# A change to a kernel

A Trainium2 kernel in raw Bass. Each change is traced through the code before it is run; then its result is given, and at the end why.

## The inputs

From the reference program:

~~~python
D_MODEL = 2048
BATCH = 1
SEQ = 256
DEPTH = 1
CHUNK = 64
N_MIXERS = 4
CONV_KERNEL = 31
LN_EPS = 1e-5
RWKV_HEAD_DIM = 64
RWKV_HEADS = D_MODEL // RWKV_HEAD_DIM
DECAY_LORA = 96
AAA_LORA = 96
GATE_LORA = 256
GN_EPS = 64e-5
SHORT_KERNEL = 3
FOX_HEAD_DIM = 128
FOX_HEADS = D_MODEL // FOX_HEAD_DIM
Q_BLOCK = 128
D_FF = 4 * D_MODEL
RMS_EPS = 1e-6
HEAD_DIM = 128
N_GDN_HEADS = 8
N_MOBA_HEADS = 8
GDN_WIDTH = N_GDN_HEADS * HEAD_DIM
MOBA_WIDTH = N_MOBA_HEADS * HEAD_DIM
MIX_WIDTH = GDN_WIDTH + MOBA_WIDTH
IN_PROJ_WIDTH = 4 * GDN_WIDTH + 2 * N_GDN_HEADS + 3 * MOBA_WIDTH
GDN_CONV = 4
GDN_CHUNK = 64
MOBA_BLOCK = 256
MOBA_TOPK = 3
MOBA_Q_CHUNK = 64
REL_BUCKETS = 32
REL_MAX_DIST = 128
MEM_LEN = 256
N_XATTN_HEADS = 4
XATTN_WIDTH = N_XATTN_HEADS * HEAD_DIM
D_FF_2 = 5632
FFN_CONV = 3
EPS = 1e-6
NEG = -1e30
_drawn_inputs = setup_inputs
def setup_inputs(seed=0):
    out = dict(first_inputs(seed))
    for name, value in second_inputs(seed + 1).items():
        if name != "x":
            out[name + "_2"] = value
    return out
def setup_inputs(seed=0):
    import zlib
    import numpy as np
    out = dict(_drawn_inputs(seed))
    spreads = {}
    factors = {'norm1_g': 3.925,
     'norm2_g': 2.963,
     'cc_b_in': 3.185,
     'cc_ln_g': 3.297,
     'cc_ln_b': 3.362,
     'mix_norm_g_2': 3.254,
     'gdn_norm_g_2': 8.0,
     'moba_norm_g_2': 4.376,
     'xattn_norm_g_2': 8.0,
     'mem_norm_g_2': 8.0,
     'ffn_norm_g_2': 12.363,
     'ffn_conv_b_2': 18.167,
     'final_norm_g_2': 7.895}
    for name, (base, spread) in spreads.items():
        noise = np.random.default_rng([zlib.crc32(name.encode()), seed]).standard_normal(out[name].shape)
        drawn = base * np.exp(spread * noise) if base else spread * noise
        out[name] = __import__('jax').numpy.asarray(drawn.astype(out[name].dtype))
    for name, factor in factors.items():
        out[name] = (out[name] * factor).astype(out[name].dtype)
    return out
~~~

## The kernel

This version passes the check below. Parts that the changes do not touch are left out, as marked.

~~~python
from contextlib import ExitStack
import numpy as np
import concourse.bass as bass
from concourse import mybir
F32 = mybir.dt.float32
F32R = mybir.dt.float32r
ALU = mybir.AluOpType
ACT = mybir.ActivationFunctionType
AX = mybir.AxisListType
P = 128
T = 256
TT = T // P
D = 2048
KT = D // P
COLS = 512
CT = COLS // P
PAIR = COLS // 2
PT = PAIR // P
SLOT_K = 2
DFF = 8192
MLP_CHUNK = 1024
DFF2 = 5632
CONV_K = 31
GDN_K = 4
FFN_K = 3
HD = 128
NG = 8
NM = 8
NX = 4
CHUNK = 64
NCH = T // CHUNK
GW = NG * HD
NEG = -1e30
RAW = 4
SPLIT = 4
BUCKETS = 32
TURN_AFTER = 7
N_MLP = DFF // MLP_CHUNK
N_FFN = DFF2 // COLS
def rel_buckets(distance):
    max_exact = BUCKETS // 2
    nf = np.maximum(distance, 1).astype(np.float32)
    large = max_exact + (np.log(nf / np.float32(max_exact)) / np.float32(np.log(128 / max_exact))
# ... lines 44 to 50 stand in the diff
    i, j = np.arange(P)[:, None], np.arange(P)[None, :]
# ... lines 52 to 57 stand in the diff
    }
    out = {k: v.astype(np.float32) for k, v in out.items()}
    out["causal_neg"] = np.where(same & (i >= j), 0, NEG).astype(np.float32)
    i, j = i[:BLOCK], j[:, :BLOCK]
    blocks = [i == j]
    for n in range(1, 6):
        m = ((i >> n) == (j >> n)) & (((i >> (n - 1)) & 1) == 1) & (((j >> (n - 1)) & 1) == 0)
        blocks += [m, m.T] if n == 1 else [m.T]
    blocks = np.concatenate(blocks + [np.zeros((BLOCK, BLOCK), bool)], axis=1).astype(np.float32)
    for n in range(2):
        out[f"blocks_{n + 1}"] = np.tile(blocks[:, n * P:(n + 1) * P], (P // BLOCK, 1))
    return np.stack([out[k] for k in MASKS], axis=1)
def bucket_rows():
    distance = 255 - np.arange(BIAS_W)
    hot = (rel_buckets(np.maximum(distance, 0))[None, :] == np.arange(BUCKETS)[:, None]).astype(np.float32)
    neg = np.where(distance >= 0, 0, NEG).astype(np.float32)
    return hot, np.broadcast_to(neg, (NM, BIAS_W)).copy()
VECTORS = [("norm1_g", 16), ("norm2_g", 16), ("cc_b_in", 32), ("cc_dw_b", 16), ("cc_ln_g", 16),
           ("cc_ln_b", 16), ("cc_b_out", 16), ("final_g", 16), ("mix_norm_g_2", 16), ("gdn_norm_g_2", 1),
           ("moba_norm_g_2", 1), ("xattn_norm_g_2", 16), ("mem_norm_g_2", 16), ("ffn_norm_g_2", 16),
           ("ffn_conv_b_2", 44), ("final_norm_g_2", 16)]
FILTERS = [("cc_dw", 16, CONV_K), ("gdn_conv_w_2", 24, GDN_K), ("ffn_conv_w_2", 44, FFN_K)]
def columns():
    at, n = {}, 0
    for name, tiles in VECTORS:
        at[name] = n
        n += tiles
    for name, tiles, taps in FILTERS:
        at[name] = n
        n += tiles * taps
    return at, n
COL, N_COLS = columns()
class Signal:
    def __init__(self, handle, step=1):
        self.handle, self.step, self.count, self.values, self.rehearsing = handle, step, 0, {}, True
    def mark(self, *key):
        self.count += self.step
        if key:
            self.values[key] = self.count
        return self.handle, self.step
    def note(self, *key):
        self.values[key] = self.count
    def at(self, *key):
        if self.rehearsing:
            return self.handle, self.values.get(key, 1)
        return self.handle, self.values[key]
    def last(self):
        return self.handle, self.count
class Ring:
    def __init__(self, buffers):
        self.buffers, self.n, self.holder, self.place, self.given = buffers, 0, {}, {}, {}
    def take(self, *key):
        i = self.n % len(self.buffers)
        self.n += 1
        before = self.holder.get(i)
        self.holder[i], self.place[key] = key, i
        return self.buffers[i], self.given.get(before, [])
    def at(self, *key):
        return self.buffers[self.place.get(key, 0)]
# ... lines 117 to 170 left out
EARLY = KT // SLOT_K * 2
WARM = 5
WIDE_K = SLOT_K * COLS // PAIR
class Kernel:
    def __init__(self, nc, stack, dram):
        self.nc, self.stack, self.dram = nc, stack, dram
        self.signals = []
        self.pe_done, self.act_done, self.dve_done, self.pool_done = (
            self.new_signal(n) for n in ("pe_done", "act_done", "dve_done", "pool_done"))
        self.w_landed = [self.new_signal(f"w_landed{i}", 16) for i in range(RAW)]
        self.x_landed = [self.new_signal(f"x_landed{n}", 16) for n in range(KT // PT)]
        self.mem_landed = [self.new_signal(f"mem_landed{g}", 16) for g in range(CT)]
        self.w_early = [self.new_signal(f"w_early{i}", 16) for i in range(SPLIT)]
        self.landed = {n: self.new_signal(f"{n}_landed", 16) for n in (
            "masks", "columns", "more masks", "filters", "one_hot", "bias_neg", "rel_bias", "w_ba", "heads", "bias")}
        self.bias_stored, self.x_stored = self.new_signal("bias_stored", 16), self.new_signal("x_stored", 16)
        self.buffers()
        self.plan()
        self.rings = [self.acc, self.bank, self.sq, self.tmp, self.gate, self.glu, self.ffn_pad, self.ffn_gate] = [
            Ring(b) for b in (self.acc_buf, self.bank_buf, self.sq_buf, self.tmp_buf, self.gate_buf, self.glu_buf,
                              self.ffn_pad_buf, self.ffn_gate_buf)]
        self.rewind()
    def new_signal(self, name, step=1):
        self.signals.append(Signal(self.stack.enter_context(self.nc.semaphore(name)), step))
        return self.signals[-1]
    def sbuf(self, name, shape, dt=F32, stack=None):
        return (stack or self.stack).enter_context(self.nc.sbuf_tensor(name, shape, dt))[:]
    def psum(self, name, shape):
        return self.stack.enter_context(self.nc.psum_tensor(name, shape, F32))[:]
    def col(self, name, i, n=1):
        return self.cols[:, COL[name] + i:COL[name] + i + n]
    def m(self, name):
        return self.mask[:, MASKS.index(name), :]
    def block_mask(self, name):
        n = BLOCK_MASKS.index(name)
        at = n * BLOCK % P
        return self.m(f"blocks_{n * BLOCK // P + 1}")[:, at:at + BLOCK]
    def buffers(self):
        self.x = self.sbuf("x_residual", [P, KT, T])
        with ExitStack() as early:
            self.normed = self.sbuf("h_plain", [P, KT, T], F32, early)
        self.h = side_by_side(self.sbuf("h_operand", [P, KT, 2, T], F32R))
        self.mem_k = self.sbuf("mem_k", [P, NX, T])
        self.mem_v = self.sbuf("mem_v", [P, TT, NX * HD])
        self.w_raw = [self.sbuf(f"w_raw{i}", [P, SLOT_K, COLS]) for i in range(RAW)]
        with ExitStack() as early:
            self.mem_in = self.sbuf("mem_in", [P, KT, T], F32, early)
        self.w_hi = [self.sbuf(f"w_hi{i}", [P, SLOT_K, COLS], F32R) for i in range(SPLIT)]
        with ExitStack() as early:
            self.w_first = [self.sbuf(f"w_first{i}", [P, SLOT_K, COLS], F32, early) for i in range(SPLIT)]
        self.w_lo = [self.sbuf(f"w_lo{i}", [P, SLOT_K, COLS], F32R) for i in range(SPLIT)]
        self.sq_buf = [self.sbuf("squares", [P, CT, T])]
        self.tmp_buf = [self.sbuf(f"scratch{i}", [P, CT, T]) for i in range(2)]
        self.square_sum = [b.rearrange("p k t -> p (k t)") for b in self.tmp_buf]
        rows = self.sbuf("rows", [P, 2, T])
        self.row = {norm: rows[:, i % 2, :] for i, norm in enumerate(NORMS)}
        self.double_gain = self.sbuf("double_gain", [P, KT])
        self.mask = self.sbuf("masks", [P, len(MASKS), P])
        self.cols = self.sbuf("feature_columns", [P, N_COLS])
        self.eps = self.sbuf("epsilons", [P, 3])
        self.acc_buf = [self.psum(f"product{i}", [P, 2 * 512]) for i in range(2)]
        self.bank_buf = [self.psum(f"small{i}", [P, 512]) for i in range(4)]
        with ExitStack() as first:
            sb = lambda name, shape, dt=F32: self.sbuf(name, shape, dt, first)
            with ExitStack() as early:
                self.mem_scaled, self.squares = (self.sbuf(n, [P, KT, T], F32, early) for n in ("mem_scaled", "first_squares"))
            with ExitStack() as early:
                self.sbuf("below_conv_hi", [P, KT, T], F32R, early)
                conv_hi = self.sbuf("conv_hi", [P, KT, T], F32R, early)
            hidden = sb("mlp_hidden", [P, KT, 2, T], F32R)
            self.u = sb("conv_out", [P, KT, T])
            self.gate_buf = [sb(f"gate{i}", [P, PT, T]) for i in range(2)]
            self.glu_buf = [sb(f"glu{i}", [P, PT, CONV_K - 1 + T]) for i in range(3)]
            self.mean, self.mem_col = sb("mean", [P, T]), sb("mem_column", [P, TT])
            self.conv_operand = Operand(conv_hi, sb("conv_lo", [P, KT, T], F32R))
        first, second = (b.rearrange("p k t -> p (k t)") for b in self.tmp_buf)
        self.hot, self.neg, self.rel = first[0:BUCKETS, 0:BIAS_W], second[0:NM, 0:BIAS_W], second[0:BUCKETS, COLS:COLS + NM]
        self.inputs = [self.sbuf(f"heads{g}", [P, 4, CT, T]) for g in range(2)]
# ... lines 249 to 256 stand in the diff
            self.moba_small, self.moba_root = sb("moba_small", [P, NM, 3, TT]), sb("moba_root", [P, NM, TT])
            self.v_own = sb("moba_v", [P, TT, NM * HD])
            below_mid = 2 * NG + 8 * TT * NG + 3 * 2 * TT * NG + 3 * TT * NG + TT * 2 * NG + TT + NM * 3 * TT + NM * TT + TT * NM * HD
            self.work = sb("delta_work", [P, 5, TT, CT, P])
            self.state, self.ends = sb("state", [P, CT, HD]), sb("last_decay", [P, TT, 2, NG])
            self.pad = sb("conv_pad", [P, CT, GDN_K - 1 + T])
# ... lines 263 to 268 stand in the diff
        by_token = lambda x: x.rearrange("p k t -> p (k t)").rearrange("p (t h n) -> p t h n", t=TT, h=CT)
        self.v_beta = self.o = [by_token(x[:, 3]) for x in self.inputs]
        self.z_tok = [by_token(z) for z in self.z]
        self.mq, self.mk = self.q_t, self.k_t
        self.decay, self.a, self.a_t, self.u_t, self.qk_t = ([self.work[:, n, t] for t in range(TT)] for n in range(5))
        flat = lambda n: self.work[:, n].rearrange("p t h n -> p (t h n)")
        by_block = lambda x: x.rearrange("p (s t h n) -> p s t h n", t=TT, h=CT, n=BLOCK)
        self.inv_u = by_block(flat(0)[:, 0:CT * P])
        self.y = by_block(flat(0)[:, CT * P:CT * P + CT * P // 2])
        self.sums_by_row = flat(1)[:, 0:2 * T]
        self.qk_squares = [flat(n).rearrange("p (h t) -> p h t", h=CT) for n in (1, 2)]
        off = self.sq_buf[0].rearrange("p k t -> p (k t)")
        self.a_blocks, self.off = by_block(off[:, 0:CT * P]), by_block(off[:, CT * P:CT * P + CT * P // 2])
        self.kb, self.kd = (by_token(b) for b in self.tmp_buf)
        self.bias_sb = self.work[:, 0:2].rearrange("p a t h n -> p (a t h n)").rearrange("p (h j) -> p h j", h=NM)
        self.moba_e = [flat(2), flat(3), flat(4)]
        self.cross_q = self.inputs[0][:, 0]
        self.cross_e = [x.rearrange("p k t -> p (k t)") for x in (*(self.inputs[1][:, 1 + i] for i in range(3)), self.inputs[0][:, 1])]
        self.cross_small = self.inputs[1][:, 0].rearrange("p k t -> p (k t)")[:, 0:NX * 3 * TT].rearrange(
            "p (h a t) -> p h a t", h=NX, a=3)
        self.cross_col = self.inputs[1][:, 0].rearrange("p k t -> p (k t)")[:, NX * 3 * TT:NX * 3 * TT + TT]
        spare = self.inputs[1].rearrange("p a k t -> p (a k t)")
        wide = FFN_K - 1 + T
        self.ffn_pad_buf = [spare[:, i * CT * wide:(i + 1) * CT * wide].rearrange("p (k t) -> p k t", k=CT) for i in range(2)]
        self.ffn_gate_buf = [self.inputs[0][:, 2 + i] for i in range(2)]
        ct = MLP_CHUNK // P
        self.mlp_mid = [side_by_side(hidden[:, i * ct:(i + 1) * ct]) for i in range(2)]
        self.ffn_mid = [side_by_side(self.mid.both[:, i * CT:(i + 1) * CT]) for i in range(FFN_MID)]
        self.w_raw_wide, self.w_hi_wide, self.w_lo_wide = (
            [w.rearrange("p k n -> p (k n)").rearrange("p (k n) -> p k n", n=PAIR) for w in ws] for ws in (self.w_raw, self.w_hi, self.w_lo))
    def rewind(self):
        for s in self.signals:
            s.count = 0
        for r in self.rings:
            r.n, r.holder = 0, {}
        self.pe_beside, self.act_beside, self.dve_beside, self.pool_beside = (Threads() for _ in range(4))
    def plan(self):
        d = self.dram
        self.parts, self.slots, self.on_pool, self.order = [], {}, [], {}
        def product(key, name, col, pool, k0=0, n=D):
            first = len(self.parts)
            for r in range(k0, k0 + n, SLOT_K * P):
                self.parts.append([d[name][r:r + SLOT_K * P, col:col + COLS].rearrange("(k p) n -> p k n", p=P)])
            self.slots[key] = range(first, len(self.parts))
            self.on_pool += [pool and i % pool == 0 for i in self.slots[key]]
        def wide(key, name, col, k0=0, n=D, in_turn=False):
            steps, rows = [], range(k0, k0 + n, WIDE_K * P)
            for s, half in [(s, half) for s in range(len(rows)) for half in range(2)] if in_turn else [
                    (s, half) for half in range(2) for s in range(len(rows))]:
                steps.append((half, s, len(self.parts)))
                c = col + half * PAIR
                self.parts.append([d[name][rows[s]:rows[s] + WIDE_K * P, c:c + PAIR].rearrange("(k p) n -> p k n", p=P)])
                self.on_pool.append(False)
            self.order[key] = [(half, s, i, s == len(rows) - 1) for half, s, i in steps]
        for b in range(D // PAIR):
            first = len(self.parts)
            for r in range(0, D, SLOT_K * P):
# ... lines 326 to 345 left out
        for b in MOBA_BLOCKS:
            product(("moba", b), "w_in_2", 4 * GW + 2 * NG + b * COLS, 2)
        for g in range(2):
            product(("w_in", 3, g), "w_in_2", 3 * GW + g * COLS, 2)
        for half, b in W_OUT_ORDER:
            product(("w_out", half, b), "w_out_2", b * COLS, 2, half * GW, GW)
        wide(("xq",), "w_xq_2", 0)
        for b, half in XO_ORDER:
# ... lines 354 to 473 left out
    for half, s, i, last in k.order[key]:
# ... lines 475 to 498 left out
    for half, s, i, last in k.order[key]:
# ... lines 500 to 504 left out
    for half, s, i, last in k.order[key]:
# ... lines 506 to 510 left out
    for half, s, i, last in k.order[key]:
# ... lines 512 to 593 left out
def pe_total(k, pe, norm):
# ... lines 595 to 598 left out
    pe.matmul(bank[:, 0:T], k.m("ones"), k.square_sum[0][:, 0:T], start=True, stop=True).then_inc(*k.pe_done.mark("total", norm))
def act_row(k, act, norm, row_free):
# ... lines 601 to 603 left out
    act.activation(k.row[norm], k.bank.at("total", norm)[:, 0:T], ACT.Sqrt, bias=k.eps[:, 0:1], scale=1.0 / D).then_inc(
# ... lines 605 to 612 left out
        done = dve.scalar_tensor_tensor(out=out[:, t, :], in0=src[:, t, :], scalar=k.col(gain, g * CT + t), in1=k.row[norm],
                                        op0=ALU.mult, op1=ALU.mult)
# ... lines 615 to 634 left out
def dve_residual(k, dve, key, b, acc, before, bias=None):
# ... lines 636 to 641 left out
        done = dve.tensor_tensor(x, x, y, ALU.add)
# ... lines 643 to 651 left out
def act_prepare(k, act, norm, b, x, target_free, made, gain, half=None):
# ... lines 653 to 656 left out
        done = act.activation(x.hi[:, n, :], k.x[:, n, :], ACT.Copy, scale=gain_column(k, gain, n))
    done.then_inc(*k.act_done.mark("hi", norm, b, half))
    k.act_done.note("hi", norm, b)
def dve_prepare(k, dve, norm, b, gain, x, half=None):
    dve.wait_ge(*k.act_done.at("hi", norm, b, half))
    for n in tiles_of(b, half):
        done = dve.scalar_tensor_tensor(out=x.lo[:, n, :], in0=k.x[:, n, :], scalar=gain_column(k, gain, n),
                                        in1=x.hi[:, n, :].bitcast(F32), op0=ALU.mult, op1=ALU.subtract)
# ... lines 665 to 696 left out
def pool_conformer(k, pool):
    for i, v in enumerate([1e-6, 1e-5, 128e-6]):
        pool.memset(k.eps[:, i:i + 1], v).then_inc(*k.pool_done.mark("eps"))
    for buf in k.glu_buf:
        pool.memset(buf[:, :, 0:CONV_K - 1], 0.0).then_inc(*k.pool_done.mark("glu padded"))
def pe_sum_of_squares(k, pe, norm, n_before):
# ... lines 703 to 708 left out
    pe.matmul(bank[:, 0:T], k.m("ones"), k.squares[:, 0, :], start=True, stop=True).then_inc(*k.pe_done.mark("total", norm))
# ... lines 710 to 720 left out
def pe_conformer(k, pe):
# ... lines 722 to 725 left out
    def mem_column():
# ... lines 727 to 731 left out
        for t in range(TT):
            done = pe.transpose(bank[:, cut(t)], k.row["mem_norm"][:, cut(t)], k.m("identity"))
        done.then_inc(*k.pe_done.mark("mem column"))
        yield
    def bias_rows():
# ... lines 737 to 743 left out
        pe.matmul(bank[0:NM, 0:BIAS_W], k.rel, k.hot, start=True, stop=True).then_inc(*k.pe_done.mark("bias rows"))
        yield
    def add_to_mean(b):
# ... lines 747 to 749 left out
        for n in range(CT):
            t, rows = b * PT + n, slice(n * STRIP, (n + 1) * STRIP)
            done = pe.matmul(bank[rows, 0:T], k.m("ones")[:, 0:STRIP], k.u[:, t, :], start=b == 0, stop=b == D // PAIR - 2)
        if b == D // PAIR - 2:
            done.then_inc(*k.pe_done.mark("strips of mean"))
# ... lines 755 to 768 left out
    def sums_of_layer_norm():
# ... lines 770 to 774 left out
        for t in range(PT):
            done = pe.matmul(bank[:, 0:T], k.m("ones"), k.squares[:, t, :], start=t == 0, stop=t == PT - 1)
# ... lines 777 to 785 left out
    def mean():
        pe.wait_ge(*k.act_done.at("strips of mean"))
        pe.matmul(k.bank.at("mean")[:, T:2 * T], k.m("ones"), k.mean, start=True, stop=True).then_inc(*k.pe_done.mark("mean"))
# ... lines 789 to 795 left out
def act_conformer(k, act):
    d = k.dram
    act.dma_start(k.cols[:, 0:COL["cc_dw"]], d["feature_columns"][:, 0:COL["cc_dw"]]).then_inc(*k.landed["columns"].mark(0))
    act.wait_ge(*k.pool_done.at("eps"))
    act.activation(k.mem_col[:, 0:1], k.eps[:, 0:1], ACT.Sqrt).then_inc(*k.act_done.mark())
# ... lines 801 to 809 left out
    def root(norm):
        act.wait_ge(*k.pe_done.at("total", norm))
        act.activation(k.row[norm], k.bank.at("total", norm)[:, 0:T], ACT.Sqrt, bias=k.eps[:, 0:1], scale=1.0 / D).then_inc(
# ... lines 813 to 856 left out
    for b in range(D // PAIR):
# ... lines 858 to 863 left out
        if b == 6:
            act.wait_ge(*k.bias_stored.at("one row"))
            act.dma_start(d["bias_rows"][:, 1:, :], d["bias_rows"][:, 0:1, :].broadcast_to([NM, P - 1, BIAS_W])).then_inc(
# ... lines 867 to 878 left out
    act.wait_ge(*k.pe_done.at("strips of mean"))
    act.activation(k.mean, k.bank.at("mean")[:, 0:T], ACT.Copy).then_inc(*k.act_done.mark("strips of mean"))
# ... lines 881 to 888 left out
    act.activation(k.row["layer_norm"], k.bank.at("variance")[:, 0:T], ACT.Sqrt, bias=k.eps[:, 1:2], scale=1.0 / D).then_inc(
# ... lines 890 to 910 left out
def dve_conformer(k, dve):
# ... lines 912 to 925 left out
    def bias_rows():
        dve.wait_ge(*k.pe_done.at("bias rows"))
        dve.wait_ge(*k.landed["bias_neg"].at(0))
        dve.tensor_tensor(k.neg, k.neg, k.bank.at("bias rows")[0:NM, 0:BIAS_W], ALU.add).then_inc(*k.dve_done.mark("bias rows"))
# ... lines 930 to 1043 left out
        before = [k.act_done.at("squares", "norm1", b), k.x_landed[PT * b].at(0), k.x_landed[PT * b + 1].at(0)]
# ... lines 1045 to 1121 left out
        before = [k.dve_done.at("added", "w2", c - 1, b, half)] if c else [k.act_done.at("squares", "norm2", b)]
# ... lines 1123 to 1138 left out
def pe_two_norms(k, pe):
# ... lines 1140 to 1142 left out
    for n, name in enumerate(("mix_norm", "final1")):
        pe.wait_ge(*k.dve_done.at("sums", name))
        done = pe.matmul(bank[:, n * T:(n + 1) * T], k.m("ones"), k.square_sum[n][:, 0:T], start=True, stop=True)
    done.then_inc(*k.pe_done.mark("total", "mix_norm"))
    yield
def act_two_norms(k, act):
# ... lines 1149 to 1151 left out
    act.activation(r1, k.bank.at("total", "mix_norm")[:, 0:T], ACT.Sqrt, bias=k.eps[:, 0:1], scale=1.0 / D).then_inc(
        *k.act_done.mark("root", "final1"))
    act.wait_ge(*k.dve_done.at("mean of scaled squares"))
    act.activation(r2, r2, ACT.Sqrt, bias=k.eps[:, 0:1], scale=1.0 / D).then_inc(*k.act_done.mark("root", "mix_norm"))
    yield
def dve_two_norms(k, dve):
# ... lines 1158 to 1163 left out
    dve.tensor_tensor(r2, r2, r1, ALU.mult).then_inc(*k.dve_done.mark("mean of scaled squares"))
# ... lines 1165 to 1176 left out
def pe_gates(k, pe):
    n = 2 * NG
# ... lines 1179 to 1184 left out
    for t in range(TT):
        done = pe.transpose(bank[:, cut(t)], k.row["mix_norm"][:, cut(t)], k.m("identity"))
# ... lines 1187 to 1206 left out
    for t in range(TT):
        done = pe.transpose(bank[:, t * n:(t + 1) * n], k.ba_rows[:, cut(t)], k.m("identity")[0:n, 0:n])
# ... lines 1209 to 1213 left out
    bank, free = k.bank.take("sums of g")
# ... lines 1215 to 1217 left out
    for t in range(TT):
        pe.matmul(bank[:, t * NG:(t + 1) * NG], k.m("cumsum"), k.g[:, t, :], start=True, stop=True)
        pe.matmul(bank[:, (TT + t) * NG:(TT + t + 1) * NG], k.m("same_chunk"), k.g[:, t, :], start=True, stop=True)
    ends, free = k.bank.take("ends of odd chunks")
    for f in free:
        pe.wait_ge(*f)
    for odd, at in ((0, bank[:, NCH * NG:]), (1, ends)):
        r = half_of(odd)
        for t in range(TT):
            done = pe.matmul(at[:, t * NG:(t + 1) * NG], k.m("ones")[r], k.g[r, t, :], start=True, stop=True)
    done.then_inc(*k.pe_done.mark("sums of g"))
    yield
def act_gates(k, act):
    n = 2 * NG
# ... lines 1232 to 1255 left out
    act.activation(k.beta, k.ba[:, :, 0:NG], ACT.Exp, scale=-1.0).then_inc(*k.act_done.mark("beta exp"))
# ... lines 1257 to 1262 left out
    act.activation(ab, ab, ACT.Ln, bias=k.m("ones")[:, 0:1]).then_inc(*k.act_done.mark("softplus log"))
# ... lines 1264 to 1266 left out
    act.wait_ge(*k.pe_done.at("sums of g"))
    act.wait_ge(*k.dve_done.at("cum"))
    for odd, src in ((0, k.bank.at("sums of g")[:, NCH * NG:]), (1, k.bank.at("ends of odd chunks"))):
        act.activation(k.ends[:, :, odd, :], src[:, 0:TT * NG].rearrange("p (t n) -> p t n", t=TT), ACT.Exp).then_inc(
            *k.act_done.mark("ends"))
    k.bank.give(("ends of odd chunks",), k.act_done)
    act.wait_ge(*k.dve_done.at("k_decay log"))
    act.activation(k.k_decay, k.k_decay, ACT.Exp).then_inc(*k.act_done.mark("k_decay"))
    act.activation(k.grown, k.cum, ACT.Exp).then_inc(*k.act_done.mark("gates"))
    yield
def dve_gates(k, dve):
    n = 2 * NG
# ... lines 1279 to 1283 left out
    wide = lambda v: v.unsqueeze(1).broadcast_to([P, TT, NG])
# ... lines 1285 to 1287 left out
    dve.tensor_tensor(e, k.ba[:, :, NG:2 * NG], wide(k.dt_bias), ALU.add).then_inc(*k.dve_done.mark("a plus bias"))
    dve.wait_ge(*k.act_done.at("beta exp"))
    dve.tensor_scalar(k.beta, k.beta, 1.0, None, ALU.add).then_inc(*k.dve_done.mark())
    dve.wait_ge(*k.dve_done.last())
    dve.reciprocal(k.beta, k.beta).then_inc(*k.dve_done.mark("beta"))
    dve.wait_ge(*k.act_done.at("softplus log"))
# ... lines 1294 to 1301 left out
    bank = k.bank.at("sums of g")
    upto = bank[:, 0:TT * NG].rearrange("p (t n) -> p t n", t=TT)
    whole = bank[:, TT * NG:2 * TT * NG].rearrange("p (t n) -> p t n", t=TT)
    dve.wait_ge(*k.pe_done.at("sums of g"))
    dve.tensor_copy(k.cum, upto).then_inc(*k.dve_done.mark("cum"))
    dve.wait_ge(*k.act_done.at("ends"))
    dve.wait_ge(*k.dve_done.last())
    dve.tensor_tensor(k.k_decay, whole, k.cum, ALU.subtract).then_inc(*k.dve_done.mark("k_decay log"))
    k.bank.give(("sums of g",), k.dve_done)
# ... lines 1311 to 1322 left out
def pe_delta(k, pe, g):
# ... lines 1324 to 1335 left out
    bank = open_bank("sums of squares", g)
    for n, name in enumerate("qk"):
        pe.wait_ge(*k.act_done.at("squares", name, g))
        for h in heads:
            done = pe.matmul(bank[h * STRIP:(h + 1) * STRIP, n * T:(n + 1) * T], k.m("ones")[:, 0:STRIP], k.qk_squares[n][:, h, :],
                             start=True, stop=True)
    done.then_inc(*k.pe_done.mark("sums of squares", g))
    yield
    bank = open_bank("sums turned", g)
    pe.wait_ge(*k.act_done.at("rows of sums", g))
    for n in range(2 * TT):
        done = pe.transpose(bank[:, cut(n)], k.sums_by_row[:, cut(n)], k.m("identity"))
    done.then_inc(*k.pe_done.mark("sums turned", g))
    yield
    for t in range(TT):
        bank = open_bank("rows", g, t)
        pe.wait_ge(*k.dve_done.at("logs by column", g, t))
        for r in HALVES:
            done = pe.matmul(by_head(bank)[r, :, r], k.m("ones")[r, 0:CHUNK], k.u_t[t][r, :, r], start=True, stop=True)
# ... lines 1355 to 1367 left out
    for t in range(TT):
        if t:
# ... lines 1370 to 1372 left out
            for j, h, r in in_blocks:
                done = pe.matmul(bank[r, 0, j, h, :], k.a[j][r, h, r], k.m("identity")[r, r], start=True, stop=True)
            done.then_inc(*k.pe_done.mark("a turned", g))
            bank = by_block(open_bank("a across", g))
            for j, h, first, second in in_pairs:
                done = pe.matmul(bank[first, 1, j, h, :], k.a[j][second, h, first], k.m("identity")[second, second], start=True,
# ... lines 1379 to 1382 left out
        for h in heads:
            done = pe.transpose(bank[:, cut(h)], k.qk_t[t][:, h, :], k.m("identity"))
        done.then_inc(*k.pe_done.mark("qk turned", g, t))
        yield
    for t in range(TT):
        bank = open_bank("k turned", g, t)
        for h in heads:
            done = pe.transpose(bank[:, cut(h)], kt[:, h, cut(t)], k.m("identity"))
# ... lines 1391 to 1446 left out
            last_carried, last_read = a, b
        if carry:
            last_carried.then_inc(*k.pe_done.mark("carried", g, carry))
        if read:
            last_read.then_inc(*k.pe_done.mark("inter", g, read))
    def grown(c):
        t, r = c // TT, half_of(c)
        bank = open_bank("grown", g, c)
        if c:
            pe.wait_ge(*k.dve_done.at("v new", g, c))
        else:
            pe.wait_ge(*k.act_done.at("v", g, t))
        pe.wait_ge(*k.act_done.at("kd", g, t))
        for h in heads:
            done = pe.matmul(bank[:, cut(h)], k.kd[r, t, h, :], k.a[t][r, h, :], start=True, stop=True)
        done.then_inc(*k.pe_done.mark("grown", g, c))
    def intra(t):
        bank = open_bank("intra", g, t)
        pe.wait_ge(*k.dve_done.at("v new", g, 2 * t + 1))
        pe.wait_ge(*k.act_done.at("qk turned", g, t))
        for h in heads:
            done = pe.matmul(bank[:, cut(h)], k.qk_t[t][:, h, :], k.a[t][:, h, :], start=True, stop=True)
        done.then_inc(*k.pe_done.mark("intra", g, t))
    grown(0)
    yield
    from_state(1, None)
    yield
    grown(1)
    intra(0)
    yield
    from_state(2, 1)
    yield
    grown(2)
    yield
    from_state(3, 2)
    from_state(None, 3)
    yield
    intra(1)
    yield
    yield from idle(3)
def act_delta(k, act, g):
    heads = range(CT)
    hs = slice(g * CT, (g + 1) * CT)
    if g:
        act.wait_ge(*k.pe_done.at("intra", 0, 1))
        act.wait_ge(*k.dve_done.at("normed o", 0))
    for n, (name, x) in enumerate((("q", k.q_t[g]), ("k", k.k_t[g]))):
        act.wait_ge(*k.act_done.at("silu", g, n))
        act.activation(k.qk_squares[n], x, ACT.Square).then_inc(*k.act_done.mark("squares", name, g))
    yield
    act.wait_ge(*k.pe_done.at("sums of squares", g))
    act.activation(k.sums_by_row, k.bank.at("sums of squares", g), ACT.Copy).then_inc(*k.act_done.mark("rows of sums", g))
    k.bank.give(("sums of squares", g), k.act_done)
    act.wait_ge(*k.dve_done.at("g"))
    for t in range(TT):
        for h in heads:
# ... lines 1503 to 1508 stand in the diff
    act.wait_ge(*k.pe_done.at("sums turned", g))
    act.activation(k.logs[:, 0, :, hs], logs[0], ACT.Ln, bias=k.eps[:, 2:3], scale=float(HD)).then_inc(*k.act_done.mark())
    act.activation(k.logs[:, 1, :, hs], logs[1], ACT.Ln, bias=k.eps[:, 0:1]).then_inc(*k.act_done.mark("logs", g))
    k.bank.give(("sums turned", g), k.act_done)
    act.wait_ge(*k.act_done.last())
    act.activation(k.unit[:, :, :, hs], k.logs[:, :, :, hs], ACT.Exp, scale=-0.5).then_inc(*k.act_done.mark("unit", g))
    yield
    for t in range(TT):
        d = k.decay[t]
        act.wait_ge(*k.dve_done.at("decay log", g, t))
        for h in heads:
            act.activation(d[:, h, :], d[:, h, :], ACT.Exp, bias=k.cum[:, t, g * CT + h:g * CT + h + 1]).then_inc(
                *k.act_done.mark("decay", g, t))
    yield
    yield
    yield
    for t in range(TT):
        if t:
            act.wait_ge(*k.pe_done.at("a turned", g))
            act.activation(k.a_blocks[:, 0], by_block(k.bank.at("a turned", g))[:, 0], ACT.Copy).then_inc(
                *k.act_done.mark("a turned", g))
            k.bank.give(("a turned", g), k.act_done)
            act.wait_ge(*k.pe_done.at("a across", g))
            act.activation(k.a_blocks[:, 1], by_block(k.bank.at("a across", g))[:, 1], ACT.Copy).then_inc(
                *k.act_done.mark("a across", g))
            k.bank.give(("a across", g), k.act_done)
        act.wait_ge(*k.pe_done.at("qk turned", g, t))
        act.activation(k.qk_t[t], by_head(k.bank.at("qk turned", g, t)), ACT.Copy).then_inc(*k.act_done.mark("qk turned", g, t))
        k.bank.give(("qk turned", g, t), k.act_done)
        yield
    for t in range(TT):
        bank = k.bank.at("k turned", g, t)
        act.wait_ge(*k.pe_done.at("k turned", g, t))
        act.wait_ge(*k.dve_done.at("factors", g))
        for h in heads:
            c = g * CT + h
            act.activation(k.kb[:, t, h, :], bank[:, cut(h)], ACT.Copy, scale=k.beta_decay[:, t, c:c + 1]).then_inc(
                *k.act_done.mark("kb", g, t))
        for h in heads:
            c = g * CT + h
            act.activation(k.kd[:, t, h, :], bank[:, cut(h)], ACT.Copy, scale=k.k_decay[:, t, c:c + 1]).then_inc(
                *k.act_done.mark("kd", g, t))
        k.bank.give(("k turned", g, t), k.act_done)
    yield
    for n in LEVELS:
        act.wait_ge(*k.pe_done.at("y", g, n))
        if n > 2:
            act.wait_ge(*k.pe_done.at("step", g, n - 1))
        act.activation(k.y, by_block(k.bank.at("y", g, n))[:, 0:1], ACT.Copy).then_inc(*k.act_done.mark("y", g, n))
        k.bank.give(("y", g, n), k.act_done)
        yield
        yield
    for t in range(TT):
        act.wait_ge(*k.pe_done.at("v", g, t))
        act.activation(k.a[t], by_head(k.bank.at("v", g, t)), ACT.Copy).then_inc(*k.act_done.mark("v", g, t))
        k.bank.give(("v", g, t), k.act_done)
        act.wait_ge(*k.pe_done.at("w", g, t))
        act.activation(k.a_t[t], by_head(k.bank.at("w", g, t)), ACT.Copy).then_inc(*k.act_done.mark("w", g, t))
        k.bank.give(("w", g, t), k.act_done)
    yield
    def inter(t):
        bank, rows = k.bank.at("inter", g, t), slice(0, P) if t else slice(CHUNK, P)
        act.wait_ge(*k.pe_done.at("inter", g, 2 * t + 1))
        for h in heads:
            c = g * CT + h
            act.activation(k.o[g][rows, t, h, :], bank[rows, cut(h)], ACT.Copy, scale=k.grown[rows, t, c:c + 1]).then_inc(
                *k.act_done.mark("inter", g, t))
        k.bank.give(("inter", g, t), k.act_done)
    yield
    yield
    yield
    inter(0)
    yield
    yield
    inter(1)
    yield
    yield
    for t in range(TT):
        act.wait_ge(*k.dve_done.at("o", g, t))
        for h in heads:
            c = g * CT + h
            act.activation(k.decay[t][:, h, :], k.o[g][:, t, h, :], ACT.Square, accum_out=k.o_small[:, 0, t, c:c + 1]).then_inc(
                *k.act_done.mark("o squares", g))
    yield
    root = k.o_small[:, 0, :, hs]
    act.wait_ge(*k.dve_done.at("o sums", g))
    act.activation(root, root, ACT.Ln, bias=k.eps[:, 0:1], scale=1.0 / HD).then_inc(*k.act_done.mark())
    act.wait_ge(*k.act_done.last())
    act.activation(root, root, ACT.Exp, scale=-0.5).then_inc(*k.act_done.mark("o roots", g))
    yield
    yield
def dve_delta(k, dve, g):
    heads = range(CT)
    hs = slice(g * CT, (g + 1) * CT)
    yield
# ... lines 1604 to 1618 stand in the diff
    dve.tensor_tensor(k.beta_unit[:, :, hs], k.beta[:, :, hs], unit_k, ALU.mult).then_inc(*k.dve_done.mark("beta unit", g))
    dve.tensor_tensor(k.k_decay[:, :, hs], k.k_decay[:, :, hs], unit_k, ALU.mult).then_inc(*k.dve_done.mark())
    dve.wait_ge(*k.dve_done.at("beta unit", g))
    dve.tensor_tensor(k.beta_decay[:, :, hs], k.beta_unit[:, :, hs], k.grown[:, :, hs], ALU.mult).then_inc(
        *k.dve_done.mark("factors", g))
    yield
    for t in range(TT):
        dve.wait_ge(*k.pe_done.at("rows", g, t))
        dve.tensor_tensor(k.decay[t], four(k.m("causal_neg")), by_head(k.bank.at("rows", g, t)), ALU.subtract).then_inc(
            *k.dve_done.mark("decay log", g, t))
        k.bank.give(("rows", g, t), k.dve_done)
    yield
    for t in range(TT):
        bank = k.bank.at("kk", g, t)
        dve.wait_ge(*k.pe_done.at("kk", g, t))
        dve.wait_ge(*k.pe_done.at("sums turned", g))
        dve.wait_ge(*k.act_done.at("decay", g, t))
        for h in heads:
            c = g * CT + h
            done = dve.scalar_tensor_tensor(out=k.a[t][:, h, :], in0=bank[:, cut(h)], scalar=k.beta_unit[:, t, c:c + 1],
                                            in1=k.decay[t][:, h, :], op0=ALU.mult, op1=ALU.mult)
        done.then_inc(*k.dve_done.mark("a", g, t))
        k.bank.give(("kk", g, t), k.dve_done)
        dve.wait_ge(*k.pe_done.at("qk", g, t))
        dve.tensor_tensor(k.qk_t[t], by_head(k.bank.at("qk", g, t)), k.decay[t], ALU.mult).then_inc(*k.dve_done.mark("qk", g, t))
        k.bank.give(("qk", g, t), k.dve_done)
        yield
    inv, u = (k.inv_u[:, n] for n in range(2))
    flat = lambda x: x.rearrange("p t h n -> p (t h) n")
    a, u_full = k.work[:, 1], k.work[:, 3]
    dve.wait_ge(*k.dve_done.at("qk", g, 1))
    for r in BLOCKS:
        mask = k.block_mask("merge1")[r].unsqueeze(1).unsqueeze(1).broadcast_to([BLOCK, TT, CT, BLOCK])
        dve.tensor_tensor(inv[r], a[r, :, :, r], mask, ALU.mult).then_inc(*k.dve_done.mark("one below", "inv", g))
    yield
    yield
    dve.wait_ge(*k.act_done.at("a turned", g))
    dve.tensor_tensor(flat(u), flat(k.a_blocks[:, 0]), in_all(k.block_mask("merge1_t"), TT * CT), ALU.mult).then_inc(
        *k.dve_done.mark("one below", "u", g))
    dve.wait_ge(*k.dve_done.at("one below", "u", g))
    both = k.inv_u.rearrange("p s t h n -> p (s t h) n")
    dve.scalar_tensor_tensor(out=both, in0=both, scalar=-1.0, in1=in_all(k.block_mask("identity"), 2 * TT * CT), op0=ALU.mult,
                             op1=ALU.add).then_inc(*k.dve_done.mark("u", g, 1))
    k.dve_done.note("inv", g, 1)
    yield
    for n in LEVELS:
        yield
        bank = by_block(k.bank.at("step", g, n))
        dve.wait_ge(*k.pe_done.at("step", g, n))
        dve.wait_ge(*k.dve_done.at("u", g, n - 1))
        if n < 5:
            dve.tensor_tensor(k.inv_u, k.inv_u, bank, ALU.subtract).then_inc(*k.dve_done.mark("u", g, n))
            k.dve_done.note("inv", g, n)
        elif n == 5:
            dve.tensor_tensor(inv, inv, bank[:, 0], ALU.subtract).then_inc(*k.dve_done.mark("inv", g, n))
            dve.wait_ge(*k.pool_done.at("u zeros", g))
# ... lines 1675 to 1690 left out
    def grow(c):
        t, bank = c // TT, k.bank.at("grown", g, c)
        dve.wait_ge(*k.pe_done.at("grown", g, c))
# ... lines 1694 to 1702 left out
        k.bank.give(("grown", g, c), k.dve_done)
# ... lines 1704 to 1729 left out
    total, twice = k.o_small[:, 0, :, hs], k.o_small[:, 1, :, hs]
# ... lines 1731 to 1738 left out
    for t in range(TT):
        factor = k.o_small[:, 0, t, hs].unsqueeze(2).broadcast_to([P, CT, HD])
        done = dve.tensor_tensor(k.o[g][:, t], k.o[g][:, t], factor, ALU.mult)
# ... lines 1742 to 1760 left out
def pe_turn(k, pe, name, g, src, ready):
    for half in range(2):
# ... lines 1763 to 1766 left out
        for n in range(CT):
            h, t = half * 2 + n // TT, n % TT
            done = pe.transpose(bank[:, cut(n)], src(t, h), k.m("identity"))
        done.then_inc(*k.pe_done.mark(name, g, half))
def act_turned(k, act, name, g, out, gain):
    for half in range(2):
# ... lines 1773 to 1776 left out
def pe_moba(k, pe, h):
    g, own = h // CT, slice(h * HD, (h + 1) * HD)
# ... lines 1779 to 1790 left out
        done = pe.matmul(bank[:, t * P:t * P + (t + 1) * P], q[:, cut(t)], keys[:, 0:(t + 1) * P], start=True, stop=True)
# ... lines 1792 to 1797 left out
    for i, (t, n, at) in enumerate(blocks):
        done = pe.transpose(bank[:, cut(i)], e[:, at:at + P], k.m("identity"))
# ... lines 1800 to 1804 left out
    for i, (t, n, at) in enumerate(blocks):
        done = pe.matmul(bank[:, cut(t)], p_t[:, cut(i)], k.v_own[:, n, own], start=n == 0, stop=n == t)
# ... lines 1807 to 1831 left out
def dve_moba(k, dve, h):
# ... lines 1833 to 1840 left out
    for t in range(TT):
        seg = slice(t * P, t * P + (t + 1) * P)
        dve.scalar_tensor_tensor(out=e[:, seg], in0=src[:, seg], scalar=HD ** -0.5, in1=bias[:, (1 - t) * P:T], op0=ALU.mult,
# ... lines 1844 to 1860 left out
def act_moba_norm(k, act, g):
    root = k.moba_root[:, g * CT:(g + 1) * CT, :]
    act.wait_ge(*k.dve_done.at("moba sums", g))
    act.activation(root, root, ACT.Ln, scale=1.0 / HD).then_inc(*k.act_done.mark())
# ... lines 1865 to 1872 left out
def dve_moba_norm(k, dve, g):
    hs = slice(g * CT, (g + 1) * CT)
    root, total, squares = k.moba_root[:, hs, :], k.moba_small[:, hs, 1, :], k.moba_small[:, hs, 2, :]
# ... lines 1876 to 1878 left out
    dve.scalar_tensor_tensor(out=root, in0=root, scalar=HD * 1e-6, in1=squares, op0=ALU.mult, op1=ALU.add).then_inc(
# ... lines 1880 to 1882 left out
    factor = root.rearrange("p h t -> p (h t)").unsqueeze(2).broadcast_to([P, CT * TT, HD])
# ... lines 1884 to 1902 left out
def side_work(delta, head, norm):
# ... lines 1904 to 1915 left out
    yield from counted(in_turn([head(h) for h in range(CT, NM)], 3, norm(1)))
def pe_mixer(k, pe):
    def turn_v(g):
        yield from idle(TURN_AFTER - 1)
        for t in range(TT):
# ... lines 1921 to 1924 left out
            for h in range(CT):
                done = pe.transpose(bank[:, cut(h)], k.z[g][:, h, cut(t)], k.m("identity"))
# ... lines 1927 to 1950 left out
    for n, (half, b) in enumerate(W_OUT_ORDER):
        pe_product(k, pe, ("w_out", half, b), k.mid, heads_ready, k_tiles=range(half * KT // 2, (half + 1) * KT // 2),
                   held=("mixer", b), opening=half == 1, closing=half == 0)
def act_mixer(k, act):
    d = k.dram
    def start():
        act.wait_ge(*k.pe_done.at("w2", N_MLP - 1, CT - 1))
        act.wait_ge(*k.dve_done.at("mlp over"))
        act.dma_start(k.w_ba.rearrange("p (k n) -> p k n", k=KT),
                      d["w_in_2"][:, 4 * GW:4 * GW + 2 * NG].rearrange("(k p) n -> p k n", p=P)).then_inc(*k.landed["w_ba"].mark(0))
# ... lines 1961 to 1967 left out
    def turn_v(g):
        for t in range(TT):
            act.wait_ge(*k.pe_done.at("v turned", g, t))
            act.wait_ge(*k.dve_done.at("beta"))
            for h in range(CT):
                c = g * CT + h
                act.activation(k.v_beta[g][:, t, h, :], k.bank.at("v turned", g, t)[:, cut(h)], ACT.Copy,
                               scale=k.beta[:, t, c:c + 1]).then_inc(*k.act_done.mark("v turned", g))
# ... lines 1976 to 1986 left out
        psum, half = k.acc.at(("moba", b)), k.v_own[:, :, (b - 4) * COLS:(b - 3) * COLS]
# ... lines 1988 to 1993 left out
    def delta(g):
        yield from act_delta(k, act, g)
        if g:
# ... lines 1997 to 1999 left out
            skew = bass.AP(d["bias_rows"].tensor, P - 1, [[BIAS_W - 1, P], [P * BIAS_W, NM], [1, T]])
# ... lines 2001 to 2023 left out
    for half, b in W_OUT_ORDER:
        act_product(k, act, ("w_out", half, b),
                    None if half else (lambda: act_next(k, act, "xattn_norm", b, k.h, ("w_in", 3, 1), ("w_out", 0, b), "xattn_norm_g_2")))
def dve_mixer(k, dve):
# ... lines 2028 to 2031 left out
    def taps(g, part, out):
        for j in range(GDN_K):
            for t in range(CT):
                w = k.col("gdn_conv_w_2", (part * NG + g * CT + t) * GDN_K + j)
# ... lines 2036 to 2086 left out
    for half, b in W_OUT_ORDER:
        dve_product(k, dve, ("w_out", half, b), None if half else (lambda: add(b)))
def pool_mixer(k, pool):
    pool_wide_product(k, pool, ("w2", N_MLP - 1, CT - 1))
    def zeros():
# ... lines 2092 to 2095 left out
        for w in (k.w_ba_hi, k.w_ba_lo):
            pool.memset(w[:, KT * 2 * NG:].bitcast(F32), 0.0).then_inc(*k.pool_done.mark("w_ba padded"))
# ... lines 2098 to 2107 left out
def pe_cross(k, pe):
# ... lines 2109 to 2119 left out
    def turned(h):
        bank = open_bank("cross", "turned", h)
        pe.wait_ge(*k.dve_done.at("cross", "shares", h))
        for n in range(TT):
            for t in range(TT):
                i, at = n * TT + t, t * T + n * P
                done = pe.transpose(bank[:, cut(i)], k.cross_e[h][:, at:at + P], k.m("identity"))
        done.then_inc(*k.pe_done.mark("cross", "turned", h))
    def out(h):
# ... lines 2129 to 2131 left out
        for n in range(TT):
            done = pe.matmul(bank[:, 0:T], k.mem_v[:, n, h * HD:(h + 1) * HD], k.cross_e[h][:, 512 + n * T:512 + (n + 1) * T],
                             start=n == 0, stop=n == TT - 1)
        done.then_inc(*k.pe_done.mark("cross", "out", h))
    def first_heads():
# ... lines 2137 to 2142 left out
        for t in range(TT):
            done = pe.transpose(bank[:, cut(t)], k.row["xattn_norm"][:, cut(t)], k.m("identity"))
# ... lines 2145 to 2156 left out
    for n, (b, half) in enumerate(XO_ORDER):
# ... lines 2158 to 2165 left out
def act_cross(k, act):
# ... lines 2167 to 2187 left out
    def first_heads():
        yield from idle(4)
        act.activation(k.token_col[:, 0:1], k.eps[:, 0:1], ACT.Exp).then_inc(*k.act_done.mark())
        act.wait_ge(*k.pe_done.at("cross column"))
        columns = k.bank.at("cross column")[:, 0:T].rearrange("p (t n) -> p t n", t=TT)[:, :, 0]
        act.activation(k.cross_col, columns, ACT.Copy, scale=HD ** -0.5).then_inc(*k.act_done.mark("cross column"))
# ... lines 2194 to 2202 left out
    for half, s, i, last in k.order["xq",]:
# ... lines 2204 to 2215 left out
    for n, (b, half) in enumerate(XO_ORDER):
# ... lines 2217 to 2271 left out
    for half, s, i, last in k.order["xq",]:
# ... lines 2273 to 2286 left out
    for n, (b, half) in enumerate(XO_ORDER):
# ... lines 2288 to 2298 left out
def pe_ffn(k, pe):
# ... lines 2300 to 2315 left out
    pe.matmul(bank[:, 0:T], k.m("ones"), k.square_sum[0][:, 0:T], start=True, stop=False, skip_group_check=True)
    for t in range(CT):
        if t % PT == 0:
            pe.wait_ge(*k.act_done.at("squares", "final2", CT - 1, t // PT))
        done = pe.matmul(bank[:, 0:T], k.m("ones"), k.tmp_buf[1][:, t, :], start=False, stop=t == CT - 1, skip_group_check=True)
    done.then_inc(*k.pe_done.mark("total", "final2"))
def act_ffn(k, act):
# ... lines 2323 to 2363 left out
        for half in range(2):
            gained(b, tiles_of(b, half))
        yield
    def over(p, b, half):
# ... lines 2368 to 2371 left out
        if b == 0 and half == 0:
            act.activation(k.token_col[:, 0:1], k.eps[:, 0:1], ACT.Sqrt).then_inc(*k.act_done.mark())
# ... lines 2374 to 2427 left out
        before = [k.dve_done.at("added", "ffn_down", p - 1, b, half)] if p else [k.act_done.at("squares", "ffn_norm", b)]
# ... lines 2429 to 2461 left out
        for half in range(2):
# ... lines 2463 to 2540 left out
def kernel(**inputs):
# ... lines 2542 to 2549 left out
    dram["bias_rows"] = nc.dram_tensor("bias_rows", [NM, P, BIAS_W], F32, kind="Internal").ap()
# ... lines 2551 to 2553 left out
~~~

## The check

Each version is built for the chip and then run in the instruction-level simulator with its race detector on. The run must end, and the outputs must be finite and agree with the reference within bounds. A version can fail by a data race, a semaphore race, a deadlock, NaN or inf, wrong values, a read of memory that it has not written, or a refusal by the build. The simulator fills memory that was never written with NaN and refuses most reads of bytes that still belong to an earlier tile.

## Change 1, to the kernel above

~~~diff
--- before.py
+++ after.py
@@ -44,7 +44,7 @@
                          * np.float32(BUCKETS - max_exact)).astype(np.int32)
     return np.where(distance < max_exact, distance, np.minimum(large, BUCKETS - 1))
 BLOCK = 32
-MASKS = ["identity", "ones", "cumsum", "same_chunk", "causal_neg", "blocks_1", "blocks_2"]
+MASKS = ["identity", "ones", "cumsum", "same_chunk", "causal_neg", "blocks_1", "blocks_2", "half_identity"]
 BLOCK_MASKS = ["identity", "merge1"] + [f"merge{n}_t" for n in range(1, 6)]
 BIAS_W = 384
 def masks():
@@ -52,6 +52,7 @@
     same = (i // CHUNK) == (j // CHUNK)
     out = {
         "identity": i == j,
+        "half_identity": (i == j) * 0.5,
         "ones": np.ones((P, P), bool),
         "cumsum": same & (i <= j),
         "same_chunk": same,
@@ -249,8 +250,8 @@
         with ExitStack() as second:
             sb = lambda name, shape, dt=F32: self.sbuf(name, shape, dt, second)
             self.dt_bias, self.a_log = sb("dt_bias", [P, NG]), sb("a_log", [P, NG])
-            self.beta, self.g, self.cum, self.grown, self.k_decay, self.beta_unit, self.beta_decay, self.half_log = (
-                sb(n, [P, TT, NG]) for n in ("beta", "log_decay", "cum", "grown", "k_decay", "beta_unit", "beta_decay", "half_log"))
+            self.beta, self.g, self.cum, self.grown, self.k_decay, self.beta_unit, self.beta_decay = (
+                sb(n, [P, TT, NG]) for n in ("beta", "log_decay", "cum", "grown", "k_decay", "beta_unit", "beta_decay"))
             self.logs, self.unit, self.o_small = (sb(n, [P, 2, TT, NG]) for n in ("logs", "unit", "o_small"))
             self.small = sb("gate_small", [P, 3, TT, NG])
             self.ba, self.token_col = sb("ba", [P, TT, 2 * NG]), sb("token_column", [P, TT])
@@ -263,6 +264,7 @@
             self.ba_rows = sb("ba_rows", [2 * NG, T])
             self.w_ba = sb("w_ba", [P, KT * 2 * NG])
             self.w_ba_hi, self.w_ba_lo = (sb(n, [P, KT * 2 * NG + P - 2 * NG], F32R) for n in ("w_ba_hi", "w_ba_lo"))
+        self.idle_log = self.sbuf("idle_log", [P, 1])
         self.sbuf("below_mid", [P, below_mid + TT * CT * P])
         self.mid = side_by_side(self.sbuf("mid_operand", [P, KT, 2, T], F32R))
         self.q_t, self.k_t, self.z = ([x[:, n] for x in self.inputs] for n in range(3))
@@ -1503,6 +1505,7 @@
             c = g * CT + h
             act.activation(k.u_t[t][:, h, :], k.m("cumsum"), ACT.Copy, scale=k.g[:, t, c:c + 1]).then_inc(
                 *k.act_done.mark("g by column", g, t))
+    act.activation(k.idle_log, k.eps[:, 2:3], ACT.Ln).then_inc(*k.act_done.mark("table of logarithms", g))
     yield
     bank = k.bank.at("sums turned", g).rearrange("p (n t h r) -> p n t h r", n=2, t=TT, h=CT)
     logs = [bank[:, n, :, :, 0] for n in range(2)]
@@ -1604,15 +1607,13 @@
     yield
     dve.wait_ge(*k.act_done.at("gates"))
     dve.wait_ge(*k.act_done.at("logs", g))
-    dve.tensor_scalar(k.half_log[:, :, hs], k.logs[:, 1, :, hs], 0.5, None, ALU.mult).then_inc(*k.dve_done.mark("half log", g))
     unit_q, unit_k = k.unit[:, 0, :, hs], k.unit[:, 1, :, hs]
-    dve.wait_ge(*k.dve_done.at("half log", g))
     for t in range(TT):
         dve.wait_ge(*k.act_done.at("g by column", g, t))
         for h in heads:
             c = g * CT + h
             u = k.u_t[t][:, h, :]
-            done = dve.scalar_tensor_tensor(out=u, in0=k.m("identity"), scalar=k.half_log[:, t, c:c + 1], in1=u, op0=ALU.mult,
+            done = dve.scalar_tensor_tensor(out=u, in0=k.m("half_identity"), scalar=k.logs[:, 1, t, c:c + 1], in1=u, op0=ALU.mult,
                                             op1=ALU.add)
         done.then_inc(*k.dve_done.mark("logs by column", g, t))
     dve.wait_ge(*k.act_done.at("unit", g))
~~~

### Trace

**1. The hunks in order.**
- `MASKS` gains "half_identity" as its eighth name.
- `masks()` gains `(i == j) * 0.5`; the `masks` tile, `[P, len(MASKS), P]`, becomes `[P, 8, 128]`.
- `half_log` [P, 2, 8] leaves the `second` region.
- `idle_log` [P, 1] is allocated after `second` has closed and before `below_mid`.
- `act_delta` gains an Ln from `k.eps[:, 2:3]` into `idle_log`, marked "table of logarithms".
- `dve_delta` loses the `tensor_scalar`, its mark "half log" and the wait on it; the loop reads `half_identity` and `k.logs[:, 1, t, c:c + 1]`.

**2. Does the new mask hold the right numbers?** At that point `i, j` are still the [P,1] and [1,P] aranges; the slice to `BLOCK` comes later. The product is 0.5 on the diagonal, and `astype(np.float32)` is exact. `np.stack([out[k] for k in MASKS], axis=1)` puts it at index 7, and `k.m` finds it by `MASKS.index`. The other seven keep their indices, so `block_mask` still resolves `blocks_1` and `blocks_2`.

**3. Who writes mask 7 in SBUF?** The DMAs behind "masks" and "more masks" and the DRAM declaration are in left-out lines. If a slice ended at a literal 7, the row would stay NaN. The printed tile and host array both size themselves from `MASKS`. This stays open as a risk. On order, `causal_neg` and `cumsum` sit among the later masks, and `cumsum` is read by PE before "sums of g", on which DVE's own `cum` depends. DVE therefore reaches the new read after a consumer of that group.

**4. Space, in bytes per partition.** Permanent before `first`: x 16384, h 32768, mem_k and mem_v 8192, w_raw 16384, w_hi 16384, w_lo 16384, squares 4096, scratch 8192, rows 2048, double_gain 64, masks 4096, columns 994·4 = 3976, eps 12. The sum is 128980. `first` adds 32768 + 16384 + 4096 + 6864 + 1024 + 8 + 16384 = 77528, reaching 206508. The other chain is heads 32768, idle_log 4, below_mid (2434 + 1024)·4 = 13832, mid 32768, reaching 208352. The Trainium skill's SBUF page gives about 208 KiB usable, 212992. That leaves roughly 4,500 bytes; a few odd-sized tensors padded to 32 bytes do not consume it. It fits.

**5. Where does `idle_log` lie?** `second` has closed, so its bytes are free again, and the allocation starts where `second` started: on `dt_bias[:, 0]`. Is `dt_bias` still needed when ACT writes there? Its printed reader is `dve.tensor_tensor(e, k.ba[:, :, NG:2 * NG], wide(k.dt_bias), ALU.add)`, marked "a plus bias". DVE later waits on "softplus log", after which g is formed. ACT writes `idle_log` after `act.wait_ge(*k.dve_done.at("g"))`. The counts on `dve_done` only rise, so reaching "g" covers the earlier read. The Ln therefore overwrites a dead value; no printed line reads `dt_bias` again.

**6. The second trip.** For g = 1 ACT writes the same four bytes. Before that it passes `act.wait_ge(*k.pe_done.at("intra", 0, 1))`, and that PE work waited on ACT marks later than the first Ln. The skill also makes ACT strict FIFO. Nobody reads `idle_log`, so no stale read arises.

**7. Operand of the Ln.** `eps[:, 2:3]` is 128e-6, set by `pool.memset`; ACT waited for `pool_done.at("eps")`, whose key holds the third memset's count. Ln gives about -8.96, finite. Input and output are SBUF [P,1] fp32, legal on ScalarE. The added mark raises `act_done` by one; the waits are keyed, so they shift with it after the rehearsal.

**8. Does `mid` move against its neighbours?** `below_mid` still counts `8 * TT * NG`, while the region now has seven such tensors. The small tensors occupy 2418 floats, so without padding `work` starts at 9672 and `work[:, 1]` at 13768. `mid` starts at 4 + 13832 = 13836, 68 bytes past it (more if the allocator pads). Before, both were at the same address, 13832 without padding. So, counted without padding, tile 1 ends at 17932, 68 bytes into `work[:, 2]` (17864), tile 3 reaches 68 bytes into `work[:, 3]` (21960), and tile 7 reaches 68 bytes into `state` (30152).

**9. Can those 68 bytes hurt?** Tiles 8 to 15 carry the second `W_OUT` half, for MoBA, and start at 30220. They move away from `moba_e`, which is `work[:, 2]` to `work[:, 4]`, ending at 30152. Tiles 0 to 7 carry the GDN heads. Tiles 0 and 1 cover `work[:, 1]`, half of `bias_sb`, which every MoBA head's DVE step reads, so they cannot be filled correctly before head 7 has read its bias. The delicate case is tile 3 against `moba_e[1]`, last used by a head such as 7. The waits that guard the GDN turn are left out. `opening=half == 1` makes the MoBA half open the product, which points to the GDN turn coming last, after head 7's norm. No printed line shows a violation, and `state` is dead by then.

**10. Did the lost 64 bytes shift `second` against `first`?** `work` and later tensors lie 64 bytes lower, over `u`, `gate`, `glu` and `conv_lo`, which belong to the conformer; the MLP's `hidden` lies under the heads. `w_ba` is loaded only after "w2" and "mlp over". No printed access is exposed.

**11. The changed DVE read.** `k.logs[:, 1, :, hs]` is written by the second Ln, marked "logs" for g. DVE has `dve.wait_ge(*k.act_done.at("logs", g))` before the loop. First trip: t 0, c 0; last for g = 1: t 1, c 7, within NG = 8. The scalar is [P,1] fp32. Both tensor inputs start at partition 0, so the skill's quadrant hang does not apply. The removed wait protected only `half_log`, which has no remaining reader in the printed lines.

**12. Values.** Before: 1 × (0.5·log) + u. Now: 0.5 × log + u, the same bits on the diagonal; off it, 0 × log + u, with log finite because eps is added inside the Ln. `logs` for g = 1 fills other columns, so g = 0's reads are not overwritten.

**13. Weighing.** No certain fault is found. The riskiest new access is ACT's write of `idle_log` over `dt_bias`, closed by `act.wait_ge(*k.dve_done.at("g"))`. What remains is the unseen mask DMA range (a read of memory not written if cut at seven) and the 68-byte drift of `mid` (a race or wrong values if a GDN turn starts early). The forecast is a pass.

Verdict before the run: it passes the check (chance of passing: 82 in 100).

### Result

The version failed with a data race.

~~~text
RaceCondition: Single-core race (core 0)
WRITE(mid_operand) without proper synchronization with prior op READ(delta_work) which is PE instruction #9075, but this WRITE is only synchronized with PE instructions through #9062.
Prior Instruction I-10529 :  PE Matmult wait:S[act_done]>=845 out=[dt.float32@small3_set:[[512, 128], [1, 128]]] in=[dt.float32@masks_set:[[1024, 128], [1, 128]], dt.float32@delta_work_set+3072:[[5120, 128], [1, 128]]] start_tensor_calc=True stop_tensor_calc=True is_transpose=True tile_size=(128, 128) tile_position=(0, 0) 
Current Instruction I-23445 : DVE TensorTensor wait:S[act_done]>=848 out=[dt.float32r@mid_operand_set+256:[[8192, 128], [512, 4], [1, 256]]] in=[dt.float32@heads0_set+2048:[[4096, 128], [1, 1024]], dt.float32@mid_operand_set:[[8192, 128], [512, 4], [1, 256]]] op=AluOpType.subtract  update:S[dve_done]++1
~~~

## Trying a fix

Steps 8 and 9 found it: mid_operand tile 3 enters work[:, 3], where delta_work+3072 is moba_e[1]. DVE writes tiles 0 to 3 knowing PE only through #9062; transpose #9075 still reads. The repair must realign mid with work[:, 1]: count seven gates, move idle_log behind mid.

~~~diff
--- before.py
+++ after.py
@@ -258,5 +258,5 @@
             self.moba_small, self.moba_root = sb("moba_small", [P, NM, 3, TT]), sb("moba_root", [P, NM, TT])
             self.v_own = sb("moba_v", [P, TT, NM * HD])
-            below_mid = 2 * NG + 8 * TT * NG + 3 * 2 * TT * NG + 3 * TT * NG + TT * 2 * NG + TT + NM * 3 * TT + NM * TT + TT * NM * HD
+            below_mid = 2 * NG + 7 * TT * NG + 3 * 2 * TT * NG + 3 * TT * NG + TT * 2 * NG + TT + NM * 3 * TT + NM * TT + TT * NM * HD
             self.work = sb("delta_work", [P, 5, TT, CT, P])
             self.state, self.ends = sb("state", [P, CT, HD]), sb("last_decay", [P, TT, 2, NG])
@@ -265,7 +265,7 @@
             self.w_ba = sb("w_ba", [P, KT * 2 * NG])
             self.w_ba_hi, self.w_ba_lo = (sb(n, [P, KT * 2 * NG + P - 2 * NG], F32R) for n in ("w_ba_hi", "w_ba_lo"))
-        self.idle_log = self.sbuf("idle_log", [P, 1])
         self.sbuf("below_mid", [P, below_mid + TT * CT * P])
         self.mid = side_by_side(self.sbuf("mid_operand", [P, KT, 2, T], F32R))
+        self.idle_log = self.sbuf("idle_log", [P, 1])
         self.q_t, self.k_t, self.z = ([x[:, n] for x in self.inputs] for n in range(3))
         by_token = lambda x: x.rearrange("p k t -> p (k t)").rearrange("p (t h n) -> p t h n", t=TT, h=CT)
~~~

With seven gate tensors counted, and padding left out of the figures, mid starts 13768 bytes after the heads, exactly at work[:, 1], and tile 3 ends where work[:, 3] begins. idle_log follows near 46536, past second's end near 41464 and first's end near 44760 on that scale, so it overlaps nothing. The total is about 208288 of about 212,800 bytes. Remaining risks are the unseen mask load and left-out accesses exposed by the 64-byte shift over first; both look small. Chance of passing: 90 in 100.

The patched version passed the check.

The run confirms that recounting `below_mid` and moving `idle_log` together cure the fault; neither hunk ran alone, and no chip ran the patched version. The change is kept whole and no wait is added. "The repair must realign" and "move idle_log behind mid" are too strong: a wait, or another place outside the aligned chain, could also serve. "#9075 still reads" overstates a message that reports missing order.

## Why change 1 failed

`below_mid` is a hand-kept count, and its rule comes from the layout: `mid` starts exactly on `work[:, 1]`. Before the change tiles 0 to 3 therefore ended where `moba_e[1]` begins, so the layout protected those scores and no wait had to.

A chip could be harmed: by the Trainium skill's overview engines are ordered only by semaphores, so DVE could overwrite scores before PE reads them (not run).

The trace in hindsight. Step 8 had the overlap: "tile 3 reaches 68 bytes into `work[:, 3]`", and step 9 even named tile 3 against `moba_e[1]` and head 7. Step 9 then went wrong. From `opening=half == 1` it inferred "the GDN turn coming last, after head 7's norm". That flag orders the output products; it says nothing of when DVE fills `mid`.

Its bias argument bounds only DVE: head 7's step must have read `bias_sb` before tiles 0 and 1 are filled. PE transposes that head's scores after that step, so the bias gives no order against `e[:, at:at + P]`. "No printed line shows a violation" was taken for safety where no printed line closed the overlap.

The risk of step 3 did not occur: the patched version keeps eight masks and passes. Step 13 ranked ACT's write of `idle_log` as the riskiest new access, although a printed wait closed that one and none closed the overlap of step 8.

To carry over. When a change removes or adds a tensor beside a region that a hand-written size aligns with another buffer, recompute that size and both start addresses; treat any new overlap as unsafe until the two uses of those bytes are shown to be ordered, across engines by a wait or a chain of waits.
